# A change to a kernel

A Trainium2 kernel in Tile for eight cores. Each change is traced through the code before it is run; then its result is given, and at the end why.

## The inputs

From the reference program:

~~~python
D_MODEL = 1024
BATCH = 1
SEQ = 512
DEPTH = 2
MEM_LEN = 256
RET_HEADS = 4
RET_DK = 64
RET_DV = 128
RET_CHUNK = 256
MOBA_HEADS = 4
MOBA_DH = 64
MOBA_BLOCK = 256
MOBA_TOPK = 3
MOBA_QCHUNK = 32
MEM_HEADS = 4
MEM_DH = 64
N_GROUPS = 4
EXPERTS_PER_GROUP = 4
N_EXPERTS = N_GROUPS * EXPERTS_PER_GROUP
TOPK_IN_GROUP = 2
EXPERT_FF = 512
EPS = 1e-6
PAD_MULT = 256
RET_QK = RET_HEADS * RET_DK
RET_V = RET_HEADS * RET_DV
MOBA_W = MOBA_HEADS * MOBA_DH
MEM_W = MEM_HEADS * MEM_DH
D_MIX = RET_V + MOBA_W + MEM_W
IN_SPLITS = [RET_QK, RET_QK, RET_V, RET_V, MOBA_W, MOBA_W, MOBA_W, MEM_W]
D_IN = sum(IN_SPLITS)
SPLIT_POINTS = [int(v) for v in np.cumsum(IN_SPLITS)[:-1]]
kernel_name = "hymba_retention_moba_memory_hmoe"
_drawn_inputs = setup_float32
def setup_float32(seed: int = 0) -> dict:
    key = jax.random.key(0)
    ks = jax.random.split(key, 24)
    f32 = jnp.float32
    def nrm(k, shape, fan_in):
        return jax.random.normal(k, shape, f32) * (fan_in ** -0.5)
    def gain(k, shape):
        return 1.0 + 0.02 * jax.random.normal(k, shape, f32)
    return {
        "x": jax.random.normal(ks[0], (BATCH, SEQ, D_MODEL), f32),
        "mem": jax.random.normal(ks[1], (BATCH, MEM_LEN, D_MODEL), f32),
        "norm1_g": gain(ks[2], (DEPTH, D_MODEL)),
        "w_in": nrm(ks[3], (DEPTH, D_MODEL, D_IN), D_MODEL),
        "ret_norm_g": gain(ks[4], (DEPTH, RET_HEADS, RET_DV)),
        "moba_qn_g": gain(ks[5], (DEPTH, MOBA_DH)),
        "moba_kn_g": gain(ks[6], (DEPTH, MOBA_DH)),
        "mem_norm_g": gain(ks[7], (DEPTH, D_MODEL)),
        "w_mem_kv": nrm(ks[8], (DEPTH, D_MODEL, 2 * MEM_W), D_MODEL),
        "mem_qn_g": gain(ks[9], (DEPTH, MEM_DH)),
        "mem_kn_g": gain(ks[10], (DEPTH, MEM_DH)),
        "w_out": nrm(ks[11], (DEPTH, D_MIX, D_MODEL), D_MIX),
        "norm2_g": gain(ks[12], (DEPTH, D_MODEL)),
        "w_router_grp": nrm(ks[13], (DEPTH, D_MODEL, N_GROUPS), D_MODEL),
        "b_router_grp": 0.01 * jax.random.normal(ks[14], (DEPTH, N_GROUPS), f32),
        "w_router_exp": nrm(ks[15], (DEPTH, D_MODEL, N_EXPERTS), D_MODEL),
        "b_router_exp": 0.01 * jax.random.normal(ks[16], (DEPTH, N_EXPERTS), f32),
        "w_exp_gate": nrm(ks[17], (DEPTH, N_EXPERTS, D_MODEL, EXPERT_FF), D_MODEL),
        "w_exp_up": nrm(ks[18], (DEPTH, N_EXPERTS, D_MODEL, EXPERT_FF), D_MODEL),
        "w_exp_down": nrm(ks[19], (DEPTH, N_EXPERTS, EXPERT_FF, D_MODEL), EXPERT_FF),
    }
def setup_float32(seed=0):
    import zlib
    import numpy as np
    out = dict(_drawn_inputs(seed))
    spreads = {}
    factors = {'moba_qn_g': 4.79,
     'moba_kn_g': 4.806,
     'mem_norm_g': 5.296,
     'mem_qn_g': 7.809,
     'mem_kn_g': 8.0,
     'b_router_exp': 3.018,
     'ret_norm_g': 2.91}
    for name, (base, spread) in spreads.items():
        noise = np.random.default_rng([zlib.crc32(name.encode()), seed]).standard_normal(out[name].shape)
        drawn = base * np.exp(spread * noise) if base else spread * noise
        out[name] = __import__('jax').numpy.asarray(drawn.astype(out[name].dtype))
    for name, factor in factors.items():
        out[name] = (out[name] * factor).astype(out[name].dtype)
    return out
def setup_inputs():
    return {k: jnp.asarray(v).astype(jnp.bfloat16) for k, v in setup_float32(0).items()}
~~~

## The kernel

This version passes the check below. Parts that the changes do not touch are left out, as marked.

~~~python
import numpy as np
import ml_dtypes
import concourse.bass as bass
from concourse import mybir
BF = mybir.dt.bfloat16
F16 = mybir.dt.float16
F32 = mybir.dt.float32
I32 = mybir.dt.int32
A = mybir.AluOpType
AF = mybir.ActivationFunctionType
AX = mybir.AxisListType
G8 = [list(range(8))]
EPS = 1e-6
C = 96
ROUNDS = -(-512 // C)
def input_shard_spec():
    ex = (None, ("core_a", "core_b", "hbm"), None, None)
    return {
        "w_out": (None, None, "hbm"),
        "w_router_grp": (None, "hbm", None),
        "w_router_exp": (None, "hbm", None),
        "w_exp_gate": ex,
        "w_exp_up": ex,
        "w_exp_down": ex,
    }
# ... lines 26 to 53 left out
def kernel(tc, ins, outs):
    nc = tc.nc
    V, S, T, P, SY = nc.vector, nc.scalar, nc.tensor, nc.gpsimd, nc.sync
# ... lines 57 to 64 left out
    cp = es.enter_context(tc.sbuf_pool(name="cp", bufs=1))
# ... lines 66 to 68 left out
    pd = es.enter_context(tc.psum_pool(name="pd", bufs=2))
    over = [False]
    def ps(dt=F32):
        if over[0]:
            return pd.tile([128, 512 if dt == F32 else 1024], dt, tag="pd", name="pdt")
        return pp.tile([128, 512 if dt == F32 else 1024], dt, tag="ps", name="pst")
    TAGS = {"hT0": "bigA", "hT1": "bigA", "xa0": "bigA", "xa1": "bigA", "fa": "bigA", "yx0": "bigA", "yx1": "bigA",
# ... lines 76 to 78 left out
            "xgT0": "xgT", "xgT1": "xgT", "ksq": "m3", "kn": "m10",
            "sqj": "sqj", "sqj2": "m13", "PT": "m8", "hth0": "m12", "hth1": "m13", "tg": "m7",
            "Pm": "m2"}
    BUFS = {"bigA": 2, "xres": 2}
    def sb(shape, dt, name, pool=None, **k):
        if pool is None and name in TAGS:
            k["tag"] = TAGS[name]
            if k["tag"] in BUFS and BUFS[k["tag"]] > 1:
                k["bufs"] = BUFS[k["tag"]]
        return (pool or ap_).tile(shape, dt, name=name, **k)
    def dep(later, earlier, sync=True):
        tc.add_manual_dep(later.ins, earlier.ins.name,
                          mybir.DependencyInfo(mybir.DependencyClass.Sync if sync else mybir.DependencyClass.NoSync,
                                               mybir.DependencyReason.DATA), reason="order")
    cid = sb([128, 128], BF, "cid", cp)
    S.dma_start(out=cid[:], in_=dr["cb"][:, 0, :])
    vrow = sb([8, 128], BF, "vrow", cp)
    S.dma_start(out=vrow[:], in_=ins["norm1_g"][0].rearrange("(k p) -> k p", p=128))
# ... lines 97 to 101 left out
    S.dma_start(out=vrow3[:], in_=ins["mem_norm_g"][:, :].rearrange("l (k p) -> (l k) p", p=128))
# ... lines 103 to 108 left out
    vrow4 = sb([24, 128], BF, "vrow4", cp)
    gkb = sb([128, 2, 2, 64], BF, "gkb", cp)
    P.dma_start(out=gkb[:, :, 0, :], in_=ins["mem_qn_g"][:, :].unsqueeze(0).to_broadcast([128, 2, 64]))
    P.dma_start(out=gkb[:, :, 1, :], in_=ins["mem_kn_g"][:, :].unsqueeze(0).to_broadcast([128, 2, 64]))
    P.dma_start(out=vrow4[0:16, :], in_=ins["norm2_g"][:, :].rearrange("l (k p) -> (l k) p", p=128))
    for l in range(2):
# ... lines 115 to 118 left out
    COLS = ((0, 64, hd * 64 + q4 * 1536), (64, 64, hd * 64 + q4 * 1536 + 256),
            (128, 64, hd * 128 + q4 * 1792 - hq * 64 + 512), (192, 64, hd * 128 + q4 * 1472 - hq * 64 + 576),
            (256, 128, hd * 128 + 1024))
    def load_win(l, part=range(5), gate=None):
        wv = ins["w_in"][l].rearrange("(k p) n -> p k n", p=128)
        for a in part:
            c0, n, off = COLS[a]
            off = nc.s_assert_within(SY.snap(off), 0, 2560 - n, skip_runtime_bounds_check_because="pid < 8 bounds every column offset")
            d = SY.dma_start(out=wi[l][:, :, c0:c0 + n], in_=wv[:, :, bass.ds(off, n)])
            if gate is not None:
                dep(d, gate)
    load_win(0, range(4))
    wm = [sb([128, 8, 128], BF, f"wm{l}", wp) for l in range(2)]
    def load_wm(l):
        v = ins["w_mem_kv"][l].rearrange("(k p) n -> p k n", p=128)
        SY.dma_start(out=wm[l][:, :, 0:64], in_=v[:, :, bass.ds(hd * 64, 64)])
        SY.dma_start(out=wm[l][:, :, 64:128], in_=v[:, :, bass.ds(hd * 64 + 256, 64)])
    c16 = sb([128, 2, 128], F16, "c16", cp)
    mem_sb = sb([128, 2, 1024], BF, "mem_sb", tag="yo")
    SY.dma_start(out=mem_sb[:], in_=ins["mem"][0].rearrange("(i p) d -> p i d", p=128))
    load_wm(0)
    SY.dma_start(out=c16[:], in_=dr["c16"][:])
# ... lines 141 to 160 left out
    def load_wout(l, gate=None):
        w = ins["w_out"][l]
        for d in (SY.dma_start(out=wo[l][:, 0:4, :], in_=w[0:512, :].rearrange("(k p) n -> p k n", p=128)),
                  SY.dma_start(out=wo[l][0:64, 4:8, :], in_=w[512:768, :].rearrange("(k p) n -> p k n", p=64)),
                  SY.dma_start(out=wo[l][64:128, 4:8, :], in_=w[768:1024, :].rearrange("(k p) n -> p k n", p=64))):
            if gate is not None:
                dep(d, gate)
    def load_moe(l, part, gate=None, half=None):
        e, kind = part
        t, n = {"g": (wg, "w_exp_gate"), "u": (wu, "w_exp_up"), "d": (wd, "w_exp_down")}[kind]
        ks = slice(0, t[l].shape[2]) if half is None else slice(4 * half, 4 * half + 4)
        d = SY.dma_start(out=t[l][:, e, ks], in_=ins[n][l, e].rearrange("(k p) n -> p k n", p=128)[:, ks])
        if gate is not None:
            dep(d, gate)
    load_wout(0)
    for l in range(2):
# ... lines 177 to 184 left out
    eps = sb([128, 1], F32, "eps", cp)
    V.memset(eps[:], EPS)
    ones_16 = sb([128, 128], F16, "ones_16", cp)
    V.memset(ones_16[:], 1.0)
# ... lines 189 to 192 left out
    V.memset(wrm[:], 1.0)
    def warm(n, lhs=None, p=None):
        p = ps() if p is None else p
        m = None
        for _ in range(n):
            m = T.matmul(p[:], lhsT=(ones_16[:] if lhs is None else lhs), rhs=wrm[:], start=True, stop=True)
        return m
    jk = sb([128, 1], F32, "jk", cp)
    S.activation(jk[:], eps[:], AF.Exp)
    warm(7)
    pv = ps(BF)
    T.transpose(pv[:, 0:8], vrow[:, :], identb[0:8, 0:8])
# ... lines 205 to 209 left out
    def rcol_from(ss, n, name):
        sd = sb([128, n], F32, name + "_sd")
        S.activation(sd[:], ss, AF.Sqrt, bias=eps[:], scale=1.0 / 1024)
        r = sb([128, n], F32, name)
        V.reciprocal(r[:], sd[:])
        return r
    def newton_steps(out, t, a, iters):
        r = [lambda: V.tensor_scalar(out=a.bitcast(I32), in0=t.bitcast(I32), scalar1=1, scalar2=None, op0=A.arith_shift_right),
             lambda: V.tensor_scalar(out=out.bitcast(I32), in0=a.bitcast(I32), scalar1=-1, scalar2=0x5F3759DF, op0=A.mult, op1=A.add)]
        for _ in range(iters):
            r += [lambda: V.tensor_tensor(out=a, in0=out, in1=out, op=A.mult),
                  lambda: V.scalar_tensor_tensor(out=a, in0=a, scalar=-0.5, in1=t, op0=A.mult, op1=A.mult),
                  lambda: V.scalar_tensor_tensor(out=out, in0=a, scalar=1.5, in1=out, op0=A.add, op1=A.mult)]
        return r
    def newton(out, t, a, iters):
        for f in newton_steps(out, t, a, iters):
            f()
    def weave(*lists):
        lists = [list(x) for x in lists]
        while any(lists):
            for x in lists:
                if x:
                    x.pop(0)()
    hT0 = sb([128, 4, 2, 4, 128], F16, "hT0")
    ss0 = sb([128, 4], F32, "ss0")
    sqj = sb([128, 1024], BF, "sqj")
    sqj2 = sb([128, 1024], BF, "sqj2")
    S.activation(sqj[:], x_sb[:, 0, :], AF.Square, accum_out=ss0[:, 0:1])
    for c in range(2):
        for k2 in range(4):
            pt = ps(BF)
            for a in range(2):
                for i in range(2):
                    k = 2 * k2 + a
                    T.transpose(pt[:, (2 * a + i) * 128:(2 * a + i + 1) * 128], x_sb[:, 2 * c + i, k * 128:(k + 1) * 128], identb)
            for a in range(2):
                k = 2 * k2 + a
                dst = hT0[:, 2 * c:2 * c + 2, k // 4, k % 4, :]
                src = pt[:, a * 256:(a + 1) * 256].rearrange("p (i t) -> p i t", i=2)
                if k2 % 2 == 0:
                    evl = V.tensor_scalar(out=dst, in0=src, scalar1=vec[:, k:k + 1], scalar2=None, op0=A.mult)
                else:
                    eva = S.activation(dst, src, AF.Copy, scale=vec[:, k:k + 1])
        if c == 0:
            warm(3)
    sq3 = V.tensor_tensor_reduce(out=sqj2[:], in0=x_sb[:, 3, :], in1=x_sb[:, 3, :], scale=1.0, scalar=0.0,
                                 op0=A.mult, op1=A.add, accum_out=ss0[:, 3:4])
    dep(sq3, evl, False)
    for i in (1, 2):
        sqa = S.activation(sqj[:], x_sb[:, i, :], AF.Square, accum_out=ss0[:, i:i + 1])
        dep(sqa, eva, False)
    rc0 = sb([128, 4], F32, "rc0")
    rt0 = sb([128, 4], F32, "rc0_t")
    ra0 = sb([128, 4], F32, "rc0_a")
    rcs = [lambda: V.tensor_scalar(out=rt0[:], in0=ss0[:], scalar1=1.0 / 1024, scalar2=EPS, op0=A.mult, op1=A.add)]
    rcs += newton_steps(rc0[:], rt0[:], ra0[:], 2)
    ev0 = sb([128, 4], F32, "ev0")
    V.tensor_scalar(out=ev0[:], in0=ss0[:], scalar1=EPS / 1024, scalar2=EPS * EPS, op0=A.mult, op1=A.add)
    pv2 = ps(BF)
    T.transpose(pv2[:, 32:48], vrow3[:, :], identb[0:16, 0:16])
    T.transpose(pv2[:, 0:32], vrow2[:, :], identb[0:32, 0:32])
    gk_ = V.tensor_copy(vecm[:], pv2[:, 32:48])
    dep(gk_, evl, False)
    gk_ = V.tensor_copy(vec2[:], pv2[:, 0:32])
    dep(gk_, evl, False)
    V.tensor_scalar(out=vec2[:, 16:18], in0=vec2[:, 16:18], scalar1=0.5, scalar2=None, op0=A.mult)
    vk = sb([128, 2], F32, "vk", cp)
    gk_ = V.scalar_tensor_tensor(out=vk[:], in0=vec2[:, 18:20], scalar=0.125, in1=vec2[:, 20:22], op0=A.mult, op1=A.mult)
    dep(gk_, sq3, False)
    gkm = sb([128, 2, 64], F32, "gkm", cp)
    gk_ = V.scalar_tensor_tensor(out=gkm[:], in0=gkb[:, :, 0, :], scalar=0.125, in1=gkb[:, :, 1, :], op0=A.mult, op1=A.mult)
    dep(gk_, sq3, False)
    memT = sb([128, 8, 256], BF, "memT", cp)
    evm = sb([128, 2], F32, "evm", cp)
    rcm = sb([128, 2], F32, "rcm", cp)
    whl = [sb([128, 8, 192], F16, f"whi{l}", cp) for l in range(2)]
    def mem_w(l):
        whi = whl[l]
        gb = vecm[:, 8 * l:8 + 8 * l].unsqueeze(2).to_broadcast([128, 8, 64])
        wgf = sb([128, 8, 64], F32, "wgf", tag="m8")
        P.tensor_tensor(out=wgf[:], in0=wm[l][:, :, 0:64], in1=gb, op=A.mult)
        if l == 0:
            V.tensor_tensor(out=whi[:, :, 0:64], in0=wm[l][:, :, 0:64], in1=gb, op=A.mult)
        else:
            P.tensor_copy(whi[:, :, 0:64], wgf[:])
        P.tensor_tensor(out=whi[:, :, 128:192], in0=wgf[:], in1=whi[:, :, 0:64], op=A.subtract)
        def rest():
            (P if l else V).tensor_tensor(out=whi[:, :, 64:128], in0=wm[l][:, :, 64:128], in1=gb, op=A.mult)
        if l:
            rest()
        return rest
    def mem_T():
        ev_ = []
        for k2 in range(4):
            pt = ps(BF)
            for a in range(4):
                k, i = k2 * 2 + a // 2, a % 2
                T.transpose(pt[:, a * 128:(a + 1) * 128], mem_sb[:, i, k * 128:(k + 1) * 128], identb)
            dst = memT[:, 2 * k2:2 * k2 + 2, :].rearrange("p a b -> p (a b)")
            if k2 % 2 == 0:
                ev_.append(lambda dst=dst, pt=pt: V.tensor_copy(dst, pt[:, 0:512]))
            else:
                S.copy(dst, pt[:, 0:512])
        return ev_
    def mem_sq():
        ssm = sb([128, 2], F32, "ssm")
        for i in range(2):
            S.activation(sqj[:], mem_sb[:, i, :], AF.Square, accum_out=ssm[:, i:i + 1])
        nt = sb([128, 2], F32, "nwt2")
        na = sb([128, 2], F32, "nwa2")
        return [lambda: V.tensor_scalar(out=nt[:], in0=ssm[:], scalar1=1.0 / 1024, scalar2=EPS, op0=A.mult, op1=A.add),
                lambda: V.tensor_scalar(out=evm[:], in0=nt[:], scalar1=EPS, scalar2=None, op0=A.mult)
                ] + newton_steps(rcm[:], nt[:], na[:], 2)
    def mem_kv_mm(l):
        pk = ps()
        for i in range(2):
            for k in range(8):
                mt = memT[:, k, i * 128:(i + 1) * 128]
                T.matmul(pk[:, i * 128:(i + 1) * 128], lhsT=mt, rhs=whl[l][:, k, 0:128], start=(k == 0), stop=False)
                T.matmul(pk[:, i * 128:i * 128 + 64], lhsT=mt, rhs=whl[l][:, k, 128:192], start=False, stop=(k == 7))
        return pk[:, 0:256].rearrange("p (i c) -> p i c", i=2)
    def mem_kv_fin(l, pkv):
        kn = sb([128, 2, 64], F32, "kn")
        ksq = sb([128, 2, 64], F32, "ksq")
        sk = sb([128, 2], F32, "sk", tag="sk")
        rk = sb([128, 2], F32, "rk", tag="rk")
        nt = sb([128, 2], F32, "nwt", tag="nwt")
        na = sb([128, 2], F32, "nwa", tag="nwa")
        hl2 = sb([128, 2, 2, 64], F16, f"hl2{l}", cp)
        vm = sb([128, 2, 66], F16, f"vme{l}", cp)
        for i in range(2):
            S.activation(ksq[:, i, :], pkv[:, i, 0:64], AF.Square, accum_out=sk[:, i:i + 1])
        P.memset(vm[:, :, 64:66], 1.0)
        def vals_():
            for i in range(2):
                S.activation(vm[:, i, 0:64], pkv[:, i, 64:128], AF.Copy, scale=rcm[:, i:i + 1])
        ch = [lambda: V.scalar_tensor_tensor(out=nt[:], in0=sk[:], scalar=1.0 / 64, in1=evm[:], op0=A.mult, op1=A.add)]
        ch += newton_steps(rk[:], nt[:], na[:], 2)
        def mul(dst, i):
            return lambda: V.scalar_tensor_tensor(out=dst[:, i], in0=pkv[:, i, 0:64], scalar=rk[:, i:i + 1], in1=gkm[:, l, :],
                                                  op0=A.mult, op1=A.mult)
        ch += [mul(d, i) for d in (hl2[:, :, 0, :], kn[:]) for i in range(2)]
        ch.append(lambda: V.tensor_tensor(out=hl2[:, :, 1, :], in0=kn[:], in1=hl2[:, :, 0, :], op=A.subtract))
        return hl2, vm, ch, vals_
    def mem_kT(hl2):
        pt = ps(F16)
        for i in range(2):
            T.transpose(pt[:, i * 128:(i + 1) * 128], hl2[:, i].rearrange("p a b -> p (a b)"), ident16)
        kt = sb([128, 256], F16, "kT2", tag="kT2")
        V.tensor_copy(kt[:], pt[:, 0:256])
        return kt
    x_own = xo_bf
    def hk(hT, k):
        return hT[:, :, k // 4, k % 4, :]
    def hl(hT, k, i):
        return hT[:, i, k // 4, k % 4, :]
    KA, KB = (0, 1, 4, 5), (2, 3, 6, 7)
    def dup(y, lo, hi):
        return y[lo:hi, :, 0, :], y[lo:hi, :, 1, :]
    def f4(a):
        return a.rearrange("p (j t) -> p j t", j=4)
    def bc3(r, n):
        return r.unsqueeze(2).to_broadcast([r.shape[0], r.shape[1], n])
    def finish(yt, y, gain):
        for h in range(2):
            ptr = ps(F16)
            for i in range(2):
                T.transpose(ptr[:, i * 128:(i + 1) * 128], yt[:, 2 * h + i, :], ident16)
            d = y[:, 2 * h:2 * h + 2, :, :]
            src = ptr[:, 0:256].rearrange("p (j t) -> p j t", j=2).unsqueeze(2).to_broadcast([128, 2, 2, 128])
            if h == 0:
                if gain is None:
                    V.tensor_copy(d, src)
                else:
                    V.tensor_scalar(out=d, in0=src, scalar1=gain, scalar2=None, op0=A.mult)
            else:
                S.activation(d, src, AF.Copy, scale=1.0 if gain is None else gain)
    def mix_ret(l, hT, rc, y):
        w = wi[l]
        if l == 0:
            weave(rcs)
            mem_w(1)()
            for t_ in (memT, evm, rcm):
                P.memset(t_[:], 1.0)
        rh = sb([128, 4], F32, "rh", tag="rh")
        V.tensor_scalar(out=rh[:], in0=rc[:], scalar1=0.5, scalar2=None, op0=A.mult)
        r2 = sb([128, 4], F32, "rsq", tag="rsq")
        V.tensor_tensor(out=r2[:], in0=rc[:], in1=rc[:], op=A.mult)
        pqk = ps()
        def vg(c0, ks=range(8), p=None):
            if p is None:
                p = pd.tile([128, 512], F32, tag="pd", name="pdt")
            for i in range(4):
                for k in ks:
                    T.matmul(p[:, i * 128:(i + 1) * 128], lhsT=hl(hT, k, i), rhs=w[:, k, c0:c0 + 128], start=(k == 0 and i == 0),
                             stop=(k == 7 and i == 3))
            return p
        def qk(ks):
            for k in ks:
                T.matmul(pqk[:], lhsT=w[:, k, 0:128], rhs=hk(hT, k), start=(k == 0), stop=(k == 7))
        if l:
            qk(KA)
            pvv = vg(128, KA)
            qk(KB)
        else:
            qk(range(8))
        qkr = sb([128, 512], F16, "qkr", tag="m1")
        S.copy(qkr[:], pqk[:])
        v = sb([128, 4, 128], F16, "v", tag="m6")
        th = sb([128, 4, 128], F32, "th", tag="m9")
# ... lines 420 to 422 left out
        if l:
            vg(128, KB, pvv)
        else:
            pvv = vg(128)
# ... lines 427 to 429 left out
        V.tensor_tensor(out=m1[:], in0=qkr[:], in1=rot[:, 0, :], op=A.mult)
        m2 = sb([128, 512], F16, "m2t", tag="m3")
        V.tensor_tensor(out=m2[:], in0=prt[:], in1=rot[:, 1, :], op=A.mult)
        V.tensor_tensor(out=kT[:], in0=m1[64:128, :], in1=m2[64:128, :], op=A.add)
        V.tensor_tensor(out=qT[:], in0=m1[0:64, :], in1=m2[0:64, :], op=A.add)
        for g in range(4):
            S.activation(v[:, g, :], pvv[:, g * 128:(g + 1) * 128], AF.Copy, scale=rc[:, g:g + 1])
        pgg = vg(256)
        for g in range(4):
            S.activation(th[:, g, :], pgg[:, g * 128:(g + 1) * 128], AF.Tanh, scale=rh[:, g:g + 1])
        pt = sb([128, 4, 512], F16, "ptd", tag="m7")
        for kb in range(4):
# ... lines 442 to 448 left out
        for i in range(4):
            for kb in range(i + 1):
                T.matmul(po[:, i * 128:(i + 1) * 128], lhsT=pt[:, kb, (i - kb) * 128:(i - kb + 1) * 128], rhs=v[:, kb, :],
                         start=(kb == 0), stop=(kb == i))
            S.activation(osq[:], po[:, i * 128:(i + 1) * 128], AF.Square, accum_out=so[:, i:i + 1])
        V.scalar_tensor_tensor(out=sg[:], in0=th[:], scalar=1.0, in1=f4(pgg[:]), op0=A.add, op1=A.mult)
        t1 = sb([128, 4, 128], F32, "t1", tag="m13")
        V.tensor_tensor(out=t1[:], in0=f4(po[:]), in1=sg[:], op=A.mult)
        V.tensor_tensor(out=so[:], in0=so[:], in1=r2[:], op=A.mult)
        sd = sb([128, 4], F32, "sd", tag="sd")
        S.activation(sd[:], so[:], AF.Sqrt, bias=eps[:], scale=1.0 / 128)
        V.reciprocal(sd[:], sd[:])
        V.tensor_tensor(out=sd[:], in0=sd[:], in1=r2[:], op=A.mult)
        yt = sb([128, 4, 128], F16, "yt", tag="m11")
        last_ = V.tensor_tensor(out=yt[:], in0=t1[:], in1=bc3(sd[:], 128), op=A.mult)
        finish(yt, y, vec2[:, 16 + l:17 + l])
        warm(5 if l else 19)
    mst = {}
    def mix_soft(l, hT, rc, ev, y):
        w = wi[l]
        S.activation(jk[:], eps[:], AF.Exp)
        if l:
            kT2 = mem_kT(mst["hl2"])
            vm = mst["vm"]
        va = sb([128, 4, 66], F16, "va", tag="m6")
        P.memset(va[:, :, 64:66], 1.0)
        nr = sb([128, 4, 4, 64], F16, "nr", tag="m12")
        kT = sb([64, 512], F16, "kTs", tag="m5")
        qT = sb([64, 512], F16, "qTs", tag="m4")
        cq = sb([128, 512], F16, "cq", tag="m1")
        sqs = sb([128, 4, 192], F32, "sqs", tag="m9s")
        fac = sb([128, 4, 3], F32, "fac", tag="ssq")
        nt = sb([128, 4, 3], F32, "nwt3", tag="nwt3")
        na = sb([128, 4, 3], F32, "nwa3", tag="nwa3")
        mx = sb([128, 4, 2], F32, "mx", tag="mx")
        nb = sb([128, 4, 2], F32, "nb", tag="nb")
        den = sb([128, 4, 2], F32, "denx", tag="denx")
        pS = sb([128, 10, 128], F16, "pS", tag="m13")
        pM = sb([128, 8, 128], F16, "pM", tag="m2")
        tS = sb([128, 10, 128], F16, "tS", tag="m7")
        tM = sb([128, 8, 128], F16, "tM", tag="m8")
        yt = sb([128, 4, 128], F16, "yts", tag="m11")
        pj = []
        def proj(c, ks=range(8)):
            if len(pj) == c:
                p = pd.tile([128, 512], F32, tag="pd", name="pdt")
                pj.append(p[:].rearrange("p (i s) -> p i s", i=2))
            for i in range(2):
                for k in ks:
                    T.matmul(pj[c][:, i, :], lhsT=hl(hT, k, 2 * c + i), rhs=w[:, k, 0:256], start=(k == 0 and i == 0), stop=(k == 7 and i == 1))
        def raw(c):
            cs = slice(2 * c, 2 * c + 2)
            p = pj[c]
            q_ = S.activation(sqs[:, cs, :], p[:, :, 0:192], AF.Square)
            S.copy(nr[:, cs, 0, :], p[:, :, 0:64])
            S.copy(nr[:, cs, 1:3, :], p[:, :, 128:192].unsqueeze(2).to_broadcast([128, 2, 2, 64]))
            return q_
        def norms(c):
            cs = slice(2 * c, 2 * c + 2)
            p = pj[c]
            return [lambda: V.tensor_reduce(out=nt[:, cs, :], in_=sqs[:, cs, :].rearrange("p i (h d) -> p i h d", h=3), axis=AX.X, op=A.add),
                    lambda: V.scalar_tensor_tensor(out=nt[:, cs, :], in0=nt[:, cs, :], scalar=1.0 / 64, in1=bc3(ev[:, cs], 3),
                                                   op0=A.mult, op1=A.add)
                    ] + newton_steps(fac[:, cs, :], nt[:, cs, :], na[:, cs, :], 2) + [
                lambda: V.tensor_tensor(out=nr[:, cs, 3, :], in0=p[:, :, 64:128], in1=bc3(fac[:, cs, 1], 64), op=A.mult)]
        def vals(c):
            for i in range(2):
                g = 2 * c + i
                S.activation(va[:, g, 0:64], pj[c][:, i, 192:256], AF.Copy, scale=rc[:, g:g + 1])
        def qTr(c):
            p1 = ps(F16)
            for i in range(2):
                T.transpose(p1[0:64, i * 128:(i + 1) * 128], nr[:, 2 * c + i, 0, :], ident16)
            S.copy(qT[:, 256 * c:256 * c + 256], p1[0:64, 0:256])
        def cqT(c):
            p1 = ps(F16)
            for i in range(2):
                T.transpose(p1[:, i * 128:(i + 1) * 128], nr[:, 2 * c + i, 1:3, :].rearrange("p a b -> p (a b)"), ident16)
            S.copy(cq[:, 256 * c:256 * c + 256], p1[:, 0:256])
        def kTr(c):
            p1 = pd.tile([128, 1024], F16, tag="pd", name="pdt") if l else ps(F16)
            for i in range(2):
                T.transpose(p1[0:64, i * 128:(i + 1) * 128], nr[:, 2 * c + i, 3, :], ident16)
            S.activation(kT[:, 256 * c:256 * c + 256], p1[0:64, 0:256], AF.Copy, scale=vk[0:64, l:l + 1])
        def mem_mm(h, n=0):
            p = ps()
            warm(n, p=p)
            for a in range(2):
                i = 2 * h + a
                T.matmul(p[:, a * 256:(a + 1) * 256], lhsT=cq[:, i * 128:(i + 1) * 128], rhs=kT2[:], start=True, stop=True)
            rs = slice(2 * h, 2 * h + 2)
            def exps():
                for a in range(2):
                    i = 2 * h + a
                    S.activation(pM[:, 2 * i:2 * i + 2, :].rearrange("p a b -> p (a b)"), p[:, a * 256:(a + 1) * 256], AF.Exp,
                                 bias=nb[:, i, 1:2], scale=fac[:, i, 2:3])
            return [lambda: V.tensor_reduce(out=mx[:, rs, 1], in_=p[:].rearrange("p (a m) -> p a m", a=2), axis=AX.X, op=A.max),
                    lambda: V.scalar_tensor_tensor(out=nb[:, rs, 1], in0=mx[:, rs, 1], scalar=-1.0, in1=fac[:, rs, 2],
                                                   op0=A.mult, op1=A.mult)], exps
        def moba_mm(i, nw=0):
            n = (i + 1) * 128
            b0 = i * (i + 1) // 2
            p = ps()
            warm(nw, p=p)
            T.matmul(p[:, 0:n], lhsT=qT[:, i * 128:n], rhs=kT[:, 0:n], start=True, stop=False)
            T.matmul(p[:, i * 128:n], lhsT=identb, rhs=mS, start=False, stop=True)
            def exps():
                S.activation(pS[:, b0:b0 + i + 1, :].rearrange("p a b -> p (a b)"), p[:, 0:n], AF.Exp, bias=nb[:, i, 0:1],
                             scale=fac[:, i, 0:1])
            return [lambda: V.tensor_reduce(out=mx[:, i, 0:1], in_=p[:, 0:n], axis=AX.X, op=A.max),
                    lambda: V.scalar_tensor_tensor(out=nb[:, i, 0:1], in0=mx[:, i, 0:1], scalar=-1.0, in1=fac[:, i, 0:1],
                                                   op0=A.mult, op1=A.mult)], exps
        def mobaT(lo, hi):
            p = ps(F16)
            for b in range(lo, hi):
                T.transpose(p[:, (b - lo) * 128:(b - lo + 1) * 128], pS[:, b, :], ident16)
            V.tensor_copy(tS[:, lo:hi, :].rearrange("p a b -> p (a b)"), p[:, 0:(hi - lo) * 128])
        def memTr(h):
            p = ps(F16)
            for b in range(4):
                T.transpose(p[:, b * 128:(b + 1) * 128], pM[:, 4 * h + b, :], ident16)
            d = tM[:, 4 * h:4 * h + 4, :].rearrange("p a b -> p (a b)")
            if h == 0 or l:
                V.tensor_copy(d, p[:, 0:512])
            else:
                S.copy(d, p[:, 0:512])
        def mobaPV():
            po = ps()
            for i in range(4):
                for kb in range(i + 1):
                    T.matmul(po[:, i * 66:(i + 1) * 66], lhsT=tS[:, i * (i + 1) // 2 + kb, :], rhs=va[:, kb, :], start=(kb == 0), stop=(kb == i))
            pov = po[:, 0:264].rearrange("p (i s) -> p i s", i=4)
            V.reciprocal(den[:, :, 0], pov[:, :, 64])
            V.tensor_tensor(out=yt[:, :, 0:64], in0=pov[:, :, 0:64], in1=bc3(den[:, :, 0], 64), op=A.mult)
        def memPV():
            pom = ps()
            for i in range(4):
                for kb in range(2):
                    T.matmul(pom[:, i * 66:(i + 1) * 66], lhsT=tM[:, 2 * i + kb, :], rhs=vm[:, kb, :], start=(kb == 0), stop=(kb == 1))
            pov = pom[:, 0:264].rearrange("p (i s) -> p i s", i=4)
            V.reciprocal(den[:, :, 1], pov[:, :, 64])
            V.tensor_tensor(out=yt[:, :, 64:128], in0=pov[:, :, 0:64], in1=bc3(den[:, :, 1], 64), op=A.mult)
        if l:
            for c in range(2):
                proj(c, KA)
            proj(0, KB)
        else:
            proj(0)
        raw(0)
        if l:
            proj(1, KB)
            raw(1)
            cqT(0)
            qTr(0)
            warm(2)
            cqT(1)
            qTr(1)
            vals(0)
            vals(1)
            r0, x0 = mem_mm(0)
            r1, x1 = mem_mm(1)
            n0, n1 = norms(0), norms(1)
            weave(n0[0:3])
            weave(n0[3:-1], n1[0:6])
            weave(n0[-1:])
            weave(n1[6:-1], r0)
            weave(n1[-1:], r1)
            warm(2)
            kTr(0)
            x0()
            ra, xa_ = moba_mm(0, 2)
            rb, xb_ = moba_mm(1)
            kTr(1)
            x1()
            r2_, x2 = moba_mm(2)
            r3, x3 = moba_mm(3)
            weave(ra, rb)
            xa_()
            xb_()
            weave(r2_)
            x2()
            weave(r3)
            x3()
            memTr(0)
            memTr(1)
            mobaT(0, 6)
            memPV()
            warm(2)
            mobaT(6, 10)
            mobaPV()
            warm(3)
            finish(yt, y, None)
        else:
            wv = mem_w(0)
            ev_ = mem_T()
            n0 = norms(0)
            weave(ev_[0:1], n0[0:1], ev_[1:], [wv])
            mn = mem_sq()
            proj(1)
            qTr(0)
            cqT(0)
            weave(n0[1:6])
            weave(n0[6:], mn, rcs)
            raw(1)
            n1 = norms(1)
            weave(n1[0:1])
            pkv = mem_kv_mm(0)
            hl2, vm, ch, vm_ = mem_kv_fin(0, pkv)
            kTr(0)
            vm_()
            qTr(1)
            cqT(1)
            mem_w(1)()
            ra, xa_ = moba_mm(0)
            rb, xb_ = moba_mm(1)
            warm(6)
            weave(n1[1:5], ch[0:4])
            weave(n1[5:], ch[4:9], ra + rb)
            xa_()
            xb_()
            kTr(1)
            weave(ch[9:])
            vals(0)
            vals(1)
            r2_, x2 = moba_mm(2)
            kT2 = mem_kT(hl2)
            r3, x3 = moba_mm(3)
            r0, x0 = mem_mm(0)
            r1, x1 = mem_mm(1)
            weave(r2_)
            x2()
            weave(r3)
            x3()
            weave(r0)
            x0()
            weave(r1)
            x1()
            mobaT(0, 6)
            mobaT(6, 10)
            memTr(0)
            memTr(1)
            mobaPV()
            memPV()
            finish(yt, y, None)
    rc, ev, hT = rc0, ev0, hT0
    for l in range(2):
        y = sb([128, 4, 2, 128], F16, f"y{l}")
        with tc.If(pid < 4) as cmp:
            mix_ret(l, hT, rc, y)
        with cmp.Else():
            with tc.manual_schedule(engines={mybir.EngineType.PE, mybir.EngineType.Activation, mybir.EngineType.DVE, mybir.EngineType.Pool}):
                mix_soft(l, hT, rc, ev, y)
        yr = sb([128, 8, 128], F16, f"yr{l}")
        with tc.collective(replica_groups=G8, shared_outs=[yr[:]], sems=1) as cc:
            inc = cc.remote_dma_broadcast_einops(yr[:], y[:].rearrange("p j b t -> p (j b) t"), remote_sem=cc.sems[0],
                                                 rearrange="R p S t -> S p R t")
            if l == 0:
                pv4 = ps(BF)
                T.transpose(pv4[:, 0:24], vrow4[:, :], identb[0:24, 0:24])
                V.tensor_copy(vec4[:], pv4[:, 0:24])
                pkv = mem_kv_mm(1)
                kvs = sb([128, 2, 128], F32, "kvs", cp)
                S.copy(kvs[:], pkv)
                mst["hl2"], mst["vm"], ch_, vm_ = mem_kv_fin(1, kvs[:])
                vm_()
            else:
                warm(3)
            cc.wait_inc(cc.sems[0], inc, acquire=[yr[:]])
        yo32 = sb([128, 1024], F32, f"yo{l}", tag="yo")
        P.memset(yo32[:], 0.0)
        yo = yo32[:].bitcast(F16).rearrange("p (k f) -> p k f", k=8)
        yoA = memT[:].bitcast(F16)
        P.memset(memT[:].rearrange("p k f -> p (k f)").bitcast(F32), 0.0)
        xm = sb([128, 512], F32, f"xm{l}")
        xg = sb([128, 512], F16, f"xg{l}")
        xgT = sb([128, 4, 128], F16, f"xgT{l}")
        sq2 = sb([128, 2], F32, f"sq2{l}")
        for h in range(2):
            cs = slice(h * 256, h * 256 + 256)
            po = ps()
            for k in range(8):
                m = T.matmul(po[:, 0:256], lhsT=yr[:, k, :], rhs=wo[l][:, k, cs], start=(k == 0), stop=(k == 7))
                if k == 0 and h == 0:
                    e2 = m
            V.tensor_tensor(out=xg[:, cs], in0=po[:, 0:256], in1=x_own[:, cs], op=A.add)
            V.tensor_tensor(out=xm[:, cs], in0=po[:, 0:256], in1=x_own[:, cs], op=A.add)
            S.activation(sqj[:, 0:256], xm[:, cs], AF.Square, accum_out=sq2[:, h:h + 1])
        if l:
            wd[1] = sb([128, 2, 4, 1024], BF, "wd1", wp, tag="wd")
# ... lines 738 to 740 left out
        for h in range(2):
# ... lines 742 to 744 left out
            g = 16 + 4 * l + 2 * h
            S.activation(xgT[:, 2 * h, :], ptx[:, 0:128], AF.Copy, scale=vec4[:, g:g + 1])
            V.tensor_scalar(out=xgT[:, 2 * h + 1, :], in0=ptx[:, 128:256], scalar1=vec4[:, g + 1:g + 2], scalar2=None, op0=A.mult)
        V.tensor_tensor(out=st[:, 20:21], in0=sq2[:, 0:1], in1=sq2[:, 1:2], op=A.add)
# ... lines 749 to 759 left out
        ms = es2.enter_context(tc.manual_schedule(engines={mybir.EngineType.PE, mybir.EngineType.Activation, mybir.EngineType.DVE}))
        wm_ = warm(14, xgT[:, 0, :])
        sm = sb([128, 4, 24], F32, f"sm{l}")
        sav = sa[:].rearrange("p (j b) f -> p j b f", b=2)
        e3 = V.tensor_tensor(out=sm[:], in0=sav[:, :, 0, :], in1=sav[:, :, 1, :], op=A.add)
        r2 = rcol_from(sm[:, :, 20], 4, f"r2_{l}")
        lg = sb([128, 4, 20], F32, f"lg{l}")
        V.tensor_tensor(out=lg[:], in0=sm[:, :, 0:20], in1=r2[:].unsqueeze(2).to_broadcast([128, 4, 20]), op=A.mult)
        V.tensor_tensor(out=lg[:], in0=lg[:], in1=bb[l][:].unsqueeze(1).to_broadcast([128, 4, 20]), op=A.add)
# ... lines 769 to 781 left out
        V.tensor_reduce(out=gmax[:], in_=lg[:, :, 0:4], axis=AX.X, op=A.max)
        cmp_ = sb([128, 4, 2, 4], F32, f"cmp{l}")
        V.tensor_tensor(out=cmp_[:], in0=emv.unsqueeze(2).to_broadcast([128, 4, 2, 4]),
                        in1=myv.unsqueeze(3).to_broadcast([128, 4, 2, 4]), op=A.is_gt)
        sg_ = sb([128, 4], F32, f"selg{l}")
        V.tensor_tensor(out=sg_[:].unsqueeze(2), in0=lg[:, :, bass.ds(pid // 2, 1)], in1=gmax[:].unsqueeze(2), op=A.is_ge)
        above = sb([128, 4, 2], F32, f"above{l}")
        V.tensor_reduce(out=above[:], in_=cmp_[:], axis=AX.X, op=A.add)
        selb = sb([128, 8], BF, f"selb{l}")
        sel = selb[:].rearrange("p (a b) -> p a b", b=2)
        V.scalar_tensor_tensor(out=sel, in0=above[:], scalar=1.5, in1=sg_[:].unsqueeze(2).to_broadcast([128, 4, 2]),
                               op0=A.is_lt, op1=A.mult)
        pp_ = ps()
        T.matmul(pp_[:, 0:8], lhsT=tri, rhs=selb[:], start=True, stop=False)
        for i in range(3):
            n = 3 - i
            T.matmul(pp_[:, 2 * (i + 1):8].rearrange("p (a b) -> p a b", b=2), lhsT=onesb,
                     rhs=selb[:, 2 * i:2 * i + 2].unsqueeze(1).to_broadcast([128, n, 2]), start=False, stop=(i == 2))
        pc = ps()
        for i in range(4):
            T.matmul(pc[0:1, 0:2], lhsT=onesb[:, 0:1], rhs=selb[:, 2 * i:2 * i + 2], start=(i == 0), stop=(i == 3))
        warm(5)
        posm = sb([128, 4, 2], F32, f"posm{l}")
        V.scalar_tensor_tensor(out=posm[:].rearrange("p a b -> p (a b)"), in0=pp_[:, 0:8], scalar=1.0,
# ... lines 806 to 823 left out
        V.tensor_reduce(out=cnt[:], in_=pc[0:1, 0:2], axis=AX.X, op=A.max)
# ... lines 825 to 831 left out
        V.tensor_tensor(out=eq[:], in0=em[:], in1=m1[:].unsqueeze(2).to_broadcast([128, 4, 4]), op=A.is_equal)
        V.scalar_tensor_tensor(out=eq[:], in0=eq[:], scalar=-1e30, in1=em[:], op0=A.mult, op1=A.add)
        m2 = sb([128, 4], F32, f"etb{l}")
        V.tensor_reduce(out=m2[:], in_=eq[:], axis=AX.X, op=A.max)
        ex = sb([128, 4, 7], F32, f"ex{l}")
        late = V.tensor_tensor(out=ex[:, :, 0:4], in0=lg[:, :, 0:4], in1=gmax[:].unsqueeze(2).to_broadcast([128, 4, 4]), op=A.subtract)
        V.tensor_tensor(out=ex[:, :, 4:5], in0=m2[:].unsqueeze(2), in1=m1[:].unsqueeze(2), op=A.subtract)
        V.tensor_tensor(out=ex[:, :, 5:7], in0=my[:], in1=m1[:].unsqueeze(2).to_broadcast([128, 4, 2]), op=A.subtract)
# ... lines 840 to 842 left out
        def gather(Pm):
            tg = sb([128, 8, 2, C], F16, "tg", tag="tg")
            for k2 in range(4):
# ... lines 846 to 854 left out
                else:
                    for a in range(2):
                        k = 2 * k2 + a
                        S.activation(tg[:, k].rearrange("p e c -> p (e c)"), p[:, a * 2 * C:(a + 1) * 2 * C], AF.Copy,
                                     scale=vec4[:, 8 * l + k:8 * l + k + 1])
            return tg
        def slots(Pm, sfx):
            pw = ps()
            for e in range(2):
                for i in range(4):
                    T.matmul(pw[0:C, e:e + 1], lhsT=Pm[:, i, e, :], rhs=wtb[:, i, e:e + 1], start=(i == 0), stop=(i == 3))
            ws = sb([C, 2], F32, "ws", tag="ws" + sfx)
            V.tensor_scalar(out=ws[:], in0=pw[0:C, 0:2], scalar1=0.5, scalar2=None, op0=A.mult)
            return ws
        def slotT(Pm, sfx):
            ptp = ps(F16)
            for e in range(2):
                for i in range(4):
                    T.transpose(ptp[0:C, (e * 4 + i) * 128:(e * 4 + i + 1) * 128], Pm[:, i, e, :], ident16)
            PT = sb([C, 2, 4, 128], F16, "PTs", tag="m9" if sfx else "PT")
            S.copy(PT[:, 0].rearrange("p b c -> p (b c)"), ptp[0:C, 0:512])
            V.tensor_copy(PT[:, 1].rearrange("p b c -> p (b c)"), ptp[0:C, 512:1024])
            return PT
        def gate_up(tg, e, sfx):
# ... lines 879 to 885 left out
            th = sb([128, 4 * C], F32, f"hth{e}", tag=f"hth{e}")
            S.activation(th[:], pg_[:, 0:4 * C], AF.Tanh, scale=0.5)
            V.scalar_tensor_tensor(out=th[:], in0=th[:], scalar=1.0, in1=pg_[:, 0:4 * C], op0=A.add, op1=A.mult)
            hid = sb([128, 4, C], F16, f"hid{e}", tag=f"m{4 + e}" if sfx else f"hid{e}")
            V.tensor_tensor(out=hid[:].rearrange("p a b -> p (a b)"), in0=th[:], in1=pu[:, 0:4 * C], op=A.mult)
            return hid
        def down_mm(hid, e, h):
            p = ps()
            for f in range(4):
                T.matmul(p[0:C, :], lhsT=hid[:, f, :], rhs=wd[l][:, e, f, :].rearrange("p (b g c) -> p g b c", b=2, g=2)[:, h],
                         start=(f == 0), stop=(f == 3))
            return p
        def down_ev(p, e, ws, sfx=""):
            ye = sb([C, 512], F16, f"yeh{e}", tag=("m6", "m11")[e]) if sfx else sb([C, 512], F16, f"yeh{e}", tag=f"yeh{e}", bufs=2)
            if e == 0:
                S.activation(ye[:], p[0:C, :], AF.Copy, scale=ws[:, e:e + 1])
            else:
                V.tensor_scalar(out=ye[:], in0=p[0:C, :], scalar1=ws[:, e:e + 1], scalar2=None, op0=A.mult)
            return ye
        def half_rows(t, i):
            return t[:, 2 * i:2 * i + 2, :].rearrange("p b f -> p (b f)")
        def pre_mm(extra):
            r = {}
            for i in (2,):
                r[i] = ps()
                T.matmul(r[i][:], lhsT=ident16, rhs=half_rows(extra, i), start=True, stop=False)
            return r
        def scatter(yv, PT, dst, extra=None, pre=None):
            for i in range(4):
                pre_i = pre is not None and i in pre
                p = pre[i] if pre_i else ps()
                d = half_rows(dst, i)
                for e in range(2):
                    T.matmul(p[:], lhsT=PT[:, e, i, :], rhs=yv[e][:], start=(e == 0 and not pre_i), stop=(e == 1))
                if pre_i:
                    S.copy(d, p[:])
                else:
                    V.tensor_tensor(out=d, in0=p[:], in1=d if extra is None else half_rows(extra, i), op=A.add)
        tg0 = gather(Pm0)
        gs = sb([128, 4], F32, f"gsum{l}")
        V.tensor_reduce(out=gs[:], in_=ex[:, :, 0:4], axis=AX.X, op=A.add)
        den = sb([128, 4], F32, f"den{l}")
        V.scalar_tensor_tensor(out=den[:], in0=ex[:, :, 4], scalar=1.0, in1=gs[:], op0=A.add, op1=A.mult)
        V.reciprocal(den[:], den[:])
        var = sb([128, 4], F32, f"var{l}")
        V.tensor_scalar(out=var[:], in0=sm[:, :, 20], scalar1=1.0 / 1024, scalar2=EPS, op0=A.mult, op1=A.add)
        V.tensor_tensor(out=den[:], in0=den[:], in1=var[:], op=A.mult)
        wt = sb([128, 4, 2], F32, f"wt{l}")
        V.tensor_tensor(out=wt[:], in0=ex[:, :, 5:7], in1=den[:].unsqueeze(2).to_broadcast([128, 4, 2]), op=A.mult)
        wtb = sb([128, 4, 2], BF, f"wtb{l}")
        V.tensor_tensor(out=wtb[:], in0=wt[:], in1=sel, op=A.mult)
# ... lines 937 to 993 left out
        def reduce_half(h, w_):
            p = ps()
            for k in range(8):
                m = T.matmul(p[:, 0:256], lhsT=ident16, rhs=yx[h][:, k, :], start=(k == 0), stop=(k == 7))
                if k == 0 and w_ is not None:
                    dep(m, w_, False)
            cs = slice(h * 256, h * 256 + 256)
            if l == 0:
                V.tensor_tensor(out=x_own[:, cs], in0=p[:, 0:256], in1=xm[:, cs], op=A.add)
                S.activation(sqj[:, 0:256], x_own[:, cs], AF.Square, accum_out=s1[:, h:h + 1])
            else:
                V.tensor_tensor(out=fo[:, cs], in0=p[:, 0:256], in1=xm[:, cs], op=A.add)
# ... lines 1006 to 1054 left out
~~~

## The check

Each version is built for the chip and then run in the instruction-level simulator with its race detector on. The run must end, and the outputs must be finite and agree with the reference within bounds. A version can fail by a data race, a semaphore race, a deadlock, NaN or inf, wrong values, a read of memory that it has not written, or a refusal by the build. The simulator fills memory that was never written with NaN and refuses most reads of bytes that still belong to an earlier tile. Tile gives a tile its slot at its first write; tiles of one tag take their slots in the order in which the code first writes them, while other ready work may be reordered; a deadlock over slots is found when the kernel is built. The race detector takes semaphore waits and drains, with what follows from them, as order. Queue order serves between TensorE's matmuls and transposes, except in the row-tile case below; on another engine it does not order a compute instruction's write after an earlier compute instruction's read, whatever the distance. It also counts as data races, when nothing orders them, two engines on one PSUM bank and 32-partition quadrant, reads included; two matmuls from different row tiles of one tiling mode into one bank and quadrant; and two Pool instructions in which different Q7 cores both read or both write the same 16 partitions, the cores being counted from each operand's start partition. A wait on an engine's compute instruction covers its earlier compute instructions. Most reads of SBUF or PSUM bytes last written under another tensor's name are refused, padding included.

## Change 1, to the kernel above

~~~diff
--- before.py
+++ after.py
@@ -264,7 +264,8 @@
     rcs = [lambda: V.tensor_scalar(out=rt0[:], in0=ss0[:], scalar1=1.0 / 1024, scalar2=EPS, op0=A.mult, op1=A.add)]
     rcs += newton_steps(rc0[:], rt0[:], ra0[:], 2)
     ev0 = sb([128, 4], F32, "ev0")
-    V.tensor_scalar(out=ev0[:], in0=ss0[:], scalar1=EPS / 1024, scalar2=EPS * EPS, op0=A.mult, op1=A.add)
+    def eps0():
+        V.tensor_scalar(out=ev0[:], in0=ss0[:], scalar1=EPS / 1024, scalar2=EPS * EPS, op0=A.mult, op1=A.add)
     pv2 = ps(BF)
     T.transpose(pv2[:, 32:48], vrow3[:, :], identb[0:16, 0:16])
     T.transpose(pv2[:, 0:32], vrow2[:, :], identb[0:32, 0:32])
@@ -277,8 +278,6 @@
     gk_ = V.scalar_tensor_tensor(out=vk[:], in0=vec2[:, 18:20], scalar=0.125, in1=vec2[:, 20:22], op0=A.mult, op1=A.mult)
     dep(gk_, sq3, False)
     gkm = sb([128, 2, 64], F32, "gkm", cp)
-    gk_ = V.scalar_tensor_tensor(out=gkm[:], in0=gkb[:, :, 0, :], scalar=0.125, in1=gkb[:, :, 1, :], op0=A.mult, op1=A.mult)
-    dep(gk_, sq3, False)
     memT = sb([128, 8, 256], BF, "memT", cp)
     evm = sb([128, 2], F32, "evm", cp)
     rcm = sb([128, 2], F32, "rcm", cp)
@@ -311,10 +310,12 @@
             else:
                 S.copy(dst, pt[:, 0:512])
         return ev_
+    ssm = sb([128, 2], F32, "ssm")
+    def mem_sq_v():
+        V.tensor_tensor_reduce(out=sqj2[:], in0=mem_sb[:, 0, :], in1=mem_sb[:, 0, :], scale=1.0, scalar=0.0, op0=A.mult, op1=A.add,
+                               accum_out=ssm[:, 0:1])
     def mem_sq():
-        ssm = sb([128, 2], F32, "ssm")
-        for i in range(2):
-            S.activation(sqj[:], mem_sb[:, i, :], AF.Square, accum_out=ssm[:, i:i + 1])
+        S.activation(sqj[:], mem_sb[:, 1, :], AF.Square, accum_out=ssm[:, 1:2])
         nt = sb([128, 2], F32, "nwt2")
         na = sb([128, 2], F32, "nwa2")
         return [lambda: V.tensor_scalar(out=nt[:], in0=ssm[:], scalar1=1.0 / 1024, scalar2=EPS, op0=A.mult, op1=A.add),
@@ -328,7 +329,7 @@
                 T.matmul(pk[:, i * 128:(i + 1) * 128], lhsT=mt, rhs=whl[l][:, k, 0:128], start=(k == 0), stop=False)
                 T.matmul(pk[:, i * 128:i * 128 + 64], lhsT=mt, rhs=whl[l][:, k, 128:192], start=False, stop=(k == 7))
         return pk[:, 0:256].rearrange("p (i c) -> p i c", i=2)
-    def mem_kv_fin(l, pkv):
+    def mem_kv_fin(l, pkv, kvs=None):
         kn = sb([128, 2, 64], F32, "kn")
         ksq = sb([128, 2, 64], F32, "ksq")
         sk = sb([128, 2], F32, "sk", tag="sk")
@@ -339,11 +340,15 @@
         vm = sb([128, 2, 66], F16, f"vme{l}", cp)
         for i in range(2):
             S.activation(ksq[:, i, :], pkv[:, i, 0:64], AF.Square, accum_out=sk[:, i:i + 1])
+        if kvs is not None:
+            S.copy(kvs[:], pkv)
+            pkv = kvs
         P.memset(vm[:, :, 64:66], 1.0)
         def vals_():
             for i in range(2):
                 S.activation(vm[:, i, 0:64], pkv[:, i, 64:128], AF.Copy, scale=rcm[:, i:i + 1])
-        ch = [lambda: V.scalar_tensor_tensor(out=nt[:], in0=sk[:], scalar=1.0 / 64, in1=evm[:], op0=A.mult, op1=A.add)]
+        ch = [lambda: V.scalar_tensor_tensor(out=gkm[:, l, :], in0=gkb[:, l, 0, :], scalar=0.125, in1=gkb[:, l, 1, :], op0=A.mult, op1=A.mult),
+              lambda: V.scalar_tensor_tensor(out=nt[:], in0=sk[:], scalar=1.0 / 64, in1=evm[:], op0=A.mult, op1=A.add)]
         ch += newton_steps(rk[:], nt[:], na[:], 2)
         def mul(dst, i):
             return lambda: V.scalar_tensor_tensor(out=dst[:, i], in0=pkv[:, i, 0:64], scalar=rk[:, i:i + 1], in1=gkm[:, l, :],
@@ -358,6 +363,7 @@
         kt = sb([128, 256], F16, "kT2", tag="kT2")
         V.tensor_copy(kt[:], pt[:, 0:256])
         return kt
+    kvs = sb([128, 2, 128], F32, "kvs", cp)
     x_own = xo_bf
     def hk(hT, k):
         return hT[:, :, k // 4, k % 4, :]
@@ -505,12 +511,11 @@
             return q_
         def norms(c):
             cs = slice(2 * c, 2 * c + 2)
-            p = pj[c]
             return [lambda: V.tensor_reduce(out=nt[:, cs, :], in_=sqs[:, cs, :].rearrange("p i (h d) -> p i h d", h=3), axis=AX.X, op=A.add),
                     lambda: V.scalar_tensor_tensor(out=nt[:, cs, :], in0=nt[:, cs, :], scalar=1.0 / 64, in1=bc3(ev[:, cs], 3),
                                                    op0=A.mult, op1=A.add)
                     ] + newton_steps(fac[:, cs, :], nt[:, cs, :], na[:, cs, :], 2) + [
-                lambda: V.tensor_tensor(out=nr[:, cs, 3, :], in0=p[:, :, 64:128], in1=bc3(fac[:, cs, 1], 64), op=A.mult)]
+                lambda: V.tensor_tensor(out=nr[:, cs, 3, :], in0=pj[c][:, :, 64:128], in1=bc3(fac[:, cs, 1], 64), op=A.mult)]
         def vals(c):
             for i in range(2):
                 g = 2 * c + i
@@ -639,50 +644,54 @@
             warm(3)
             finish(yt, y, None)
         else:
+            mem_sq_v()
             wv = mem_w(0)
             ev_ = mem_T()
-            n0 = norms(0)
-            weave(ev_[0:1], n0[0:1], ev_[1:], [wv])
+            wv()
             mn = mem_sq()
-            proj(1)
+            n0, n1 = norms(0), norms(1)
+            weave(ev_, n0[0:1])
+            eps0()
+            proj(1, KA)
+            pkv = mem_kv_mm(0)
+            hl2, vm, ch, vm_ = mem_kv_fin(0, pkv, kvs)
             qTr(0)
             cqT(0)
-            weave(n0[1:6])
-            weave(n0[6:], mn, rcs)
+            weave(n0[1:5], rcs[0:4])
+            weave(n0[5:-1], mn[0:6], rcs[4:8])
+            weave(n0[-1:], ch[0:2], mn[6:8], rcs[8:])
+            proj(1, KB)
+            kTr(0)
             raw(1)
-            n1 = norms(1)
+            weave(ch[2:5], mn[8:])
+            ra, xa_ = moba_mm(0)
+            rb, xb_ = moba_mm(1)
             weave(n1[0:1])
-            pkv = mem_kv_mm(0)
-            hl2, vm, ch, vm_ = mem_kv_fin(0, pkv)
-            kTr(0)
+            weave(ch[5:10], n1[1:5], ra)
+            weave(ch[10:], n1[5:-1], rb)
+            weave(n1[-1:])
+            xa_()
             vm_()
+            mem_w(1)()
             qTr(1)
             cqT(1)
-            mem_w(1)()
-            ra, xa_ = moba_mm(0)
-            rb, xb_ = moba_mm(1)
-            warm(6)
-            weave(n1[1:5], ch[0:4])
-            weave(n1[5:], ch[4:9], ra + rb)
-            xa_()
             xb_()
+            vals(0)
+            kT2 = mem_kT(hl2)
             kTr(1)
-            weave(ch[9:])
-            vals(0)
             vals(1)
-            r2_, x2 = moba_mm(2)
-            kT2 = mem_kT(hl2)
-            r3, x3 = moba_mm(3)
             r0, x0 = mem_mm(0)
             r1, x1 = mem_mm(1)
+            r2_, x2 = moba_mm(2)
+            r3, x3 = moba_mm(3)
+            weave(r0)
+            x0()
+            weave(r1)
+            x1()
             weave(r2_)
             x2()
             weave(r3)
             x3()
-            weave(r0)
-            x0()
-            weave(r1)
-            x1()
             mobaT(0, 6)
             mobaT(6, 10)
             memTr(0)
@@ -707,7 +716,6 @@
                 T.transpose(pv4[:, 0:24], vrow4[:, :], identb[0:24, 0:24])
                 V.tensor_copy(vec4[:], pv4[:, 0:24])
                 pkv = mem_kv_mm(1)
-                kvs = sb([128, 2, 128], F32, "kvs", cp)
                 S.copy(kvs[:], pkv)
                 mst["hl2"], mst["vm"], ch_, vm_ = mem_kv_fin(1, kvs[:])
                 vm_()
~~~

### Trace

1. Hunks in order.
 - The `ev0` write moves into `eps0()`.
 - The common `gkm` write is removed.
 - `ssm` is created outside. `mem_sq_v()` squares `mem_sb[:, 0, :]` on VectorE into `sqj2` (tag `m13`), and `mem_sq` keeps column 1.
 - `mem_kv_fin` gains a `kvs` argument, a ScalarE copy out of PSUM, and a `gkm` step at the head of `ch`.
 - `kvs` is created earlier in `cp`.
 - `norms` looks up `pj[c]` late.
 - The layer-0 soft branch is reordered, with `proj(1)` split into `KA` and `KB`, and `warm(6)` gone.
 - The later `kvs = sb(...)` is dropped.

2. List lengths. `newton_steps(..., 2)` gives 2 + 3·2 = 8.
 - `rcs` has 9, taken as `[0:4]`, `[4:8]`, `[8:]`.
 - `n0` has 1 + 1 + 8 + 1 = 11, taken as `[0:1]`, `[1:5]`, `[5:-1]`, `[-1:]`. `n1` uses the same cuts.
 - `mn` has 10, taken as `[0:6]`, `[6:8]`, `[8:]`.
 - `ch` has 1 + 1 + 8 + 4 + 1 = 15, taken as `[0:2]`, `[2:5]`, `[5:10]`, `[10:]`.
 Every step is issued once and in order.

3. Is `ev0` written before it is read? `eps0()` stands before `weave(n0[1:5], rcs[0:4])`, whose `n0[1]` reads `bc3(ev[:, cs], 3)`. `mix_ret(l, hT, rc, y)` takes no `ev`, so cores 0 to 3 lose nothing in layer 0. Layer 1's `ev` comes from left-out code.

4. Is `evm` ready for `ch[1]`? `mn[1]` writes it in the second weave and `ch[1]` comes in the third. `rcm` is finished by `mn[8:]`, and `vm_()` follows `xa_()`. `ch[0]` writes `gkm[:, 0, :]`, and the multiplications are `ch[10]` to `ch[13]`. Both orders hold.

5. `gkm[:, 1, :]` is now written by `ch_[0]` of `mem_kv_fin(1, kvs[:])`. That call is outside the If, so both kinds of core reach it. The lines that issue `ch_` are left out. The printed lines only put the write ahead of its readers within the list.

6. Which `kvs` does `mem_kv_fin` see? The parameter shadows the outer name. In layer 0 it is the tile: two Square activations read PSUM, `S.copy(kvs[:], pkv)` fills all 2 × 128 columns, and the closures then read `kvs`. In layer 1 it is None and `pkv` stays `kvs[:]`, filled just before by `S.copy(kvs[:], pkv)`. Cores 0 to 3 never write it in layer 0, but that full copy precedes any read of theirs.

7. PSUM groups. `proj(1, KA)` has k = 0, 1, 4, 5. Its first matmul (k = 0, i = 0) has `start`, and i = 1 at k = 0 has none, so its columns are overwritten under cleared bits. `KB` = 2, 3, 6, 7 then adds, with `stop` at k = 7, i = 1. `mem_kv_mm(0)` runs in between in its own `ps()` bank, so its two `start` matmuls cannot clear the `pd` bank. `raw(1)` follows `KB`. The two `pd` slots hold `pj[0]` and `pj[1]`, and layer 0's `kTr` takes `ps(F16)`. The sums stay right.

8. The late `pj[c]`: `n1` is built before `proj(1, KA)` appends `pj[1]`, but only its last lambda touches it, called after `raw(1)`. `n1[0:1]` reads `sqs`, written by `raw(1)`. `n0[-1:]` precedes `kTr(0)`, and `n1[-1:]` precedes `kTr(1)`. No early read results.

9. The new VectorE reduction has bf16 SBUF inputs that start at partition 0, the same start quadrant, so the hang for two inputs in different quadrants in the Trainium skill's VectorE page does not arise. `ssm[:, 0:1]` and `ssm[:, 1:2]` are both written before `mn[0]` reads `ssm`. The numbers are sound.

10. Where does `sqj2` live at that time? TAGS has `"sqj2": "m13"`, and BUFS raises only `bigA` and `xres`, so an `m13` count above 1 could come only from the pool line, which is left out. With an explicit bufs table only for those two, one slot is the reading the code suggests. `sqj2` takes it at `sq3`, in the common prologue.

11. Who else uses `m13` between `sq3` and `mem_sq_v()`? The soft branch's own `pS = sb([128, 10, 128], F16, "pS", tag="m13")` is first written in `xa_()`, after `mem_sq_v()`. The If side, however, is traced first: `with tc.If(pid < 4)` runs `mix_ret`, which has `t1 = sb([128, 4, 128], F32, "t1", tag="m13")` and writes it by `V.tensor_tensor(out=t1[:], in0=f4(po[:]), in1=sg[:], op=A.mult)`.

12. Before the change, `sqj2`'s last accessor was `sq3`, ahead of the If, so `t1` got the slot. Now the last accessor is `V.tensor_tensor_reduce(out=sqj2[:], in0=mem_sb[:, 0, :], ...)` inside the Else. A tile's release depends on all of its accessors. `t1`'s first write, in the If block, needs a release that stands behind the Else block, and the Else must directly follow its If, each block being scheduled as a unit. The If cannot be completed without the slot, and the slot cannot come free before the Else. Could the exclusivity of the branches save it? No printed line splits the tile or gives `mem_sq_v` a tile of its own. `sqj`, which `mem_sq` does use across the branches, has the separate tag `sqj`.

13. Remaining places. `wgf` (tag `m8`) for `mem_w(0)` and `mem_w(1)` is written before `tM` in `memTr`. `kn` and `ksq` are created and used as before. `mem_w(1)()` comes after `mem_kv_mm(0)`. `ra` and `rb` hold two PSUM tiles while `qTr(1)` and `cqT(1)` take more; the pool count is left out, but four score tiles are held later, as in the old order. Nothing there points to an earlier failure.

14. Weighing: arithmetic, initialisation and PSUM accumulation close. The slot cycle on `m13`, between `sqj2` (still needed in the Else) and `t1` (first written in the If), remains and would be met when the kernel is built. The forecast is a deadlock over slots. The doubt left is the hidden buffer count of the pool and the builder's handling of exclusive branches.

Verdict before the run: it deadlocks (chance of passing: 17 in 100).

### Result

The version deadlocked.

~~~text
concourse.bass_interp.DeadlockException: Deadlock detected!
Tile t1_456 (needed by I-457, InstTensorTensor from kernel.py::462) is waiting for a slot of tag 'm13' of pool 'ap' (bufs=1); all of that tag's slots are held by sqj2_218.
If the tiles on a line above must be live at the same time, raise bufs= for their tag or give some of them another tag.
Core 0, ins I-464, InstTensorTensor from kernel.py::469 deadlocked waiting for instruction I-457, InstTensorTensor from kernel.py::462 to complete in instruction I-464
Core 0, ins I-466, InstMatmult from kernel.py::383 deadlocked waiting for instruction I-464, InstTensorTensor from kernel.py::469 to complete in instruction I-466
Core 0, ins I-467, InstMatmult from kernel.py::383 deadlocked waiting for instruction I-464, InstTensorTensor from kernel.py::469 to complete in instruction I-467
Core 0, ins I-467, InstMatmult from kernel.py::383 deadlocked waiting for instruction I-466, InstMatmult from kernel.py::383 to start in instruction I-467
Core 0, ins I-468, InstTensorScalarPtr from kernel.py::390 deadlocked waiting for instruction I-466, InstMatmult from kernel.py::383 to complete in instruction I-468
Core 0, ins I-468, InstTensorScalarPtr from kernel.py::390 deadlocked waiting for instruction I-467, InstMatmult from kernel.py::383 to complete in instruction I-468
Core 0, ins I-470, InstMatmult from kernel.py::383 deadlocked waiting for instruction I-466, InstMatmult from kernel.py::383 to start in instruction I-470
Core 0, ins I-471, InstMatmult from kernel.py::383 deadlocked waiting for instruction I-
~~~

## Trying a fix

Step 12 found it: `t1_456`, first written by I-457 at line 462, waits for `m13` of pool `ap` (bufs=1), held by `sqj2_218` until `mem_sq_v()` in the Else. That reduction needs its own `m13` tile, written after `t1` and before `pS`. The message is cut.

~~~diff
--- before.py
+++ after.py
@@ -313,5 +313,6 @@
     ssm = sb([128, 2], F32, "ssm")
     def mem_sq_v():
-        V.tensor_tensor_reduce(out=sqj2[:], in0=mem_sb[:, 0, :], in1=mem_sb[:, 0, :], scale=1.0, scalar=0.0, op0=A.mult, op1=A.add,
+        sqm = sb([128, 1024], BF, "sqm", tag="m13")
+        V.tensor_tensor_reduce(out=sqm[:], in0=mem_sb[:, 0, :], in1=mem_sb[:, 0, :], scale=1.0, scalar=0.0, op0=A.mult, op1=A.add,
                                accum_out=ssm[:, 0:1])
     def mem_sq():
~~~

With `sqj2` last used at `sq3`, the `m13` tiles up to the end of layer 0's soft branch follow one another as `sqj2`, `t1`, `sqm`, `pS`, and each is finished before the next needs the slot. `sqm` has the shape and dtype of `sqj2`, so the tag grows by nothing. The deadlock may have hidden another fault: the left-out lines must still issue all of the longer `ch_`, and the reordered PSUM tiles rest on a pool count not printed. Both are likely sound. Chance of passing: 83 in 100.

The patched version passed the check.

The run confirms that the slot cycle is gone and that no second fault stood behind it for the check; the patched version was not run on a chip. The patch cures the fault and gives up no part of the change. "needs its own `m13` tile" is too narrow: a tile apart from `sqj2` serves, and its tag could be another; the message also names raising `bufs=` for the tag or giving some of its tiles another tag. The forecast's doubts about `ch_` and the PSUM pool rested on left-out lines.

## Why change 1 failed

A tile's slot returns once every access to the tile is done, and for a tile also used outside the pair that is only behind the If and its Else, which are scheduled as one unit. A tile written before the pair and used again in the Else therefore keeps its slot throughout the If arm. Before the change, `sq3` in the prologue was the last access to `sqj2`, so its slot was free before `with tc.If(pid < 4)`.

On a chip. The build stops while the instructions are being ordered, so no program exists and nothing reaches a chip.

The trace in hindsight. The forecast was right, and by the true cause. Steps 10 to 12 decided it. The list cuts in step 2 recount correctly (9, 11, 10 and 15 entries). A side remark in step 4 is wrong, and it does not bear on the verdict. Step 4 counts the weaves one too low: `weave(ev_, n0[0:1])` is the first of the branch, so `mn[1]` is in the third and `ch[1]` in the fourth, in the order that the step claims. Step 10 took one slot for `m13` as a reading, since the pool line is left out; the message confirms it. Step 12's doubt, whether exclusive arms would release the tile, is settled too: they did not. Step 5 on who issues `ch_` and step 13 on the PSUM pool's count rested on left-out lines. The deadlock did not test them; the patched version keeps both and passed, so neither brought a fault that the check finds.

To carry over. When a change adds an access, inside an arm of an If/Else or after it, to a tile first written before the If, list the tiles of the same tag first written in either arm. If such long-lived tiles hold every slot of the tag, neither arm can ever take one; a tile of the arm's own, or a free slot, avoids it.
